# A change to a kernel

A Trainium2 kernel in raw Bass. Each change is traced through the code before it is run; then its result is given, and at the end why.

## The inputs

From the reference program:

~~~python
D_MODEL = 2048
BATCH = 1
SEQ = 256
DEPTH = 1
ATTN_WIDTH = D_MODEL // 2
HEAD_DIM = 64
N_Q_HEADS = ATTN_WIDTH // HEAD_DIM
N_KV_HEADS = 2
GROUP = N_Q_HEADS // N_KV_HEADS
KV_WIDTH = N_KV_HEADS * HEAD_DIM
WINDOW = 128
BLOCK = 128
RNN_WIDTH = D_MODEL - ATTN_WIDTH
RNN_HEAD_DIM = 128
N_RNN_HEADS = RNN_WIDTH // RNN_HEAD_DIM
CHUNK = 64
MIX_WIDTH = ATTN_WIDTH + RNN_WIDTH
D_FF = 4 * D_MODEL
IN_WIDTH = ATTN_WIDTH + 2 * KV_WIDTH + 4 * RNN_WIDTH
SPLITS = tuple(int(s) for s in np.cumsum([ATTN_WIDTH, KV_WIDTH, KV_WIDTH,
                                           RNN_WIDTH, RNN_WIDTH, RNN_WIDTH]))
EPS = 1e-6
DEPTH_2 = 2
MIX = D_MODEL
D_MLA = MIX // 2
D_CONV = MIX - D_MLA
N_HEADS = 8
NOPE_DIM = 128
ROPE_DIM = 64
V_DIM = D_MLA // N_HEADS
QK_DIM = NOPE_DIM + ROPE_DIM
Q_LORA = 512
KV_LORA = 256
ROPE_THETA = 10000.0
Q_BLOCK = 128
CONV_K = 31
IN_COLS = Q_LORA + KV_LORA + ROPE_DIM + D_MLA + 2 * D_CONV + D_CONV
_drawn_inputs = setup_inputs
def setup_inputs(seed=0):
    out = dict(first_inputs(seed))
    for name, value in second_inputs(seed + 1).items():
        if name != "x":
            out[name + "_2"] = value
    return out
def setup_inputs(seed=0):
    import zlib
    import numpy as np
    out = dict(_drawn_inputs(seed))
    spreads = {}
    factors = {'rnn_lb_logits': 8.0,
     'ada_b_2': 4.919,
     'norm_g_2': 3.803,
     'q_lat_g_2': 8.0,
     'kv_lat_g_2': 8.0,
     'q_norm_g_2': 8.0,
     'k_norm_g_2': 8.0,
     'glu_b_2': 8.0,
     'dw_b_2': 8.0,
     'conv_ln_g_2': 5.493,
     'conv_ln_b_2': 8.0,
     'b_pw_2': 8.0}
    for name, (base, spread) in spreads.items():
        noise = np.random.default_rng([zlib.crc32(name.encode()), seed]).standard_normal(out[name].shape)
        drawn = base * np.exp(spread * noise) if base else spread * noise
        out[name] = __import__('jax').numpy.asarray(drawn.astype(out[name].dtype))
    for name, factor in factors.items():
        out[name] = (out[name] * factor).astype(out[name].dtype)
    return out
~~~

## The kernel

This version passes the check below. Parts that the changes do not touch are left out, as marked.

~~~python
from contextlib import ExitStack
import numpy as np
import concourse.bass as bass
from concourse import mybir
F32 = mybir.dt.float32
F32R = mybir.dt.float32r
U32 = mybir.dt.uint32
I32 = mybir.dt.int32
ACT = mybir.ActivationFunctionType
ALU = mybir.AluOpType
AX = mybir.AxisListType
EPS = 1e-6
# ... lines 13 to 28 left out
    at, out = 0, {}
# ... lines 30 to 46 left out
def constants():
# ... lines 48 to 53 left out
    rot = np.zeros((128, 128))
# ... lines 55 to 60 left out
    hotr = np.zeros((128, 32))
# ... lines 62 to 67 left out
    causal = np.concatenate([t - p[None, :], t + 128 - p[None, :], t - p[None, :]], 1)
# ... lines 69 to 72 left out
        tt = np.array([b * 2 * m + m + i for b in range(64 // m) for i in range(m)])[None, :]
# ... lines 74 to 77 left out
    at, out = 0, {}
# ... lines 79 to 104 left out
    at = 2 * sum(OUTPUT, ()).index(g)
# ... lines 106 to 108 left out
        self.e, self.signals, self.passed = e, signals, {}
    def wait_ge(self, name, value):
        if self.passed.get(name, 0) < value:
            self.passed[name] = value
            self.e.wait_ge(self.signals[name], value)
def step(nk):
    return max(2, nk // 2)
class Course:
# ... lines 117 to 120 left out
        self.strands, self.half, self.cut, self.opened, self.pace = [], 0, 0, 0, 99
        self.turn, self.held = 0, None
    def small_bank(self):
        self.turn += 1
        if 4 + self.turn % 4 == self.held:
            self.turn += 1
        return 4 + self.turn % 4
# ... lines 128 to 168 left out
        while any(s in self.strands for s in strands):
# ... lines 170 to 173 left out
        self.pair, self.taken, self.before, self.done = pair, taken, before, first + count
        self.staggered, self.onto = staggered, onto
def weight_course(t):
# ... lines 177 to 231 left out
    group, first, stored, taken, before = {}, 0, 0, 0, {}
    for tensor, g, k0, k1, kts, w, pair in order:
# ... lines 234 to 261 left out
        before[pair] = mark
# ... lines 263 to 278 left out
def tiles(nc, ctx):
# ... lines 280 to 295 left out
    sb(ctx, "HS", [128, 256])
# ... lines 297 to 300 left out
    sb(ctx, "ST", [128, 64])
    sb(ctx, "MODC", [128, 2, 3, 16])
    for i in range(8):
        m[f"PS{i}"] = ctx.enter_context(nc.psum_tensor(f"PS{i}", [128, 512], F32))
    sb(ctx, "VT", [128, 4, 256], align=1024)
# ... lines 306 to 328 left out
    sb(ctx, "COS", [128, 256])
    sb(ctx, "SIN", [128, 256])
# ... lines 331 to 339 left out
        sb(c, "KV", [128, 3, 256])
        with ExitStack() as d:
            with ExitStack() as f:
                sb(f, "QN", [128, 8, 256], align=1024)
                sb(f, "QP", [128, 4, 256])
                sb(f, "KN", [128, 8, 256])
                sb(f, "KP", [128, 4, 256])
# ... lines 347 to 352 left out
            sb(d, "R2", [128, 256])
# ... lines 354 to 356 left out
                sb(f, "QLh", [128, 4, 256], F32R)
                sb(f, "QLl", [128, 4, 256], F32R)
            with ExitStack() as f:
                sb(f, "SQR", [128, 4, 256], align=1024)
            with ExitStack() as f:
                sb(f, "S2", [128, 8, 384], align=1024)
# ... lines 363 to 365 left out
def views(m):
    col, place = columns()[0], constant_places()[0]
    def pk(name):
        a, n = col[name]
        return m["PK"][:, a:a + n]
    def cn(name):
        a, n = place[name]
        return m["CN"][:, a:a + n]
    return pk, cn
def bc_tok(v, n):
    return v.rearrange("p (o t) -> p o t", o=1).broadcast_to([128, n, 256])
def flat(v):
    return v.rearrange("p a b -> p (a b)")
PARTS = (slice(0, 128), slice(128, 384))
# ... lines 380 to 382 left out
def tensor_program(e, m, signals, plan):
    chunks, group = plan
    pe = Queue(e, signals)
    pk, cn = views(m)
    ident, ones = cn("ident"), cn("ones")
    bank = [m[f"PS{i}"] for i in range(8)]
    free = {}
    HTh, HTl, Y, VT = m["HTh"], m["HTl"], m["Y"], m["VT"]
# ... lines 391 to 394 left out
    course = Course(chunks, split, adaptive)
    def small():
        b = course.small_bank()
        if b in free:
            pe.wait_ge(*free[b])
        return b
    def mm(b, c0, c1, lhs, rhs, st, sp, rows=slice(0, 128)):
        return e.matmul(bank[b][rows, c0:c1], lhs, rhs, start=st, stop=sp, skip_group_check=True)
# ... lines 403 to 545 left out
    flags = set()
    def attention():
        QA, KA, VA, S = m["QA"], m["KA"], m["VA"], m["S"]
# ... lines 549 to 595 left out
        free[b] = ("att_part", 1)
# ... lines 597 to 601 left out
        free[b] = ("att_root", 1)
        yield
        yield
    def recurrence():
        KK = m["KK"]
        for hh in range(2):
# ... lines 608 to 611 left out
            qr = flat(m["QR"][:, 4 * hh:4 * hh + 4, :])
# ... lines 613 to 642 left out
    def head_outputs():
        HS, SR = m["HS"], m["S"][:, :, 0:256]
        VR = Y[:, 1, :].rearrange("p (t d) -> p t d", t=2)
        for hh in range(2):
            AD = flat(m["FR"][:, 4 * hh:4 * hh + 4, :]).rearrange("p (g t) -> p g t", g=8)
            for n in range(7):
                for i in range(2 * n, 2 * n + 2) if n < 2 else ():
# ... lines 650 to 654 left out
                    pe.wait_ge(*group["w_in", VALUES[hh]].taken)
                    mm(b, 0, 128, v0, AD[:, 2 * i, :], True, True)
                    mm(b, 128, 256, v0, m["AXX"][:, hh, i, :], False, False)
                    mm(b, 128, 256, v1, AD[:, 2 * i + 1, :], False, True).then_inc(signals["r_head"], 1)
                    free[b] = ("r_out", 4 * hh + i + 1)
                if n == 3:
                    b = small()
                    pe.wait_ge("cn", 16)
# ... lines 663 to 669 left out
                if n == 5:
                    pair = [small(), small()]
                    pe.wait_ge("r_ms", hh + 1)
                    for k in range(2):
                        for i, b in enumerate(pair):
                            at = 32 * i
                            op = mm(b, 256 * k, 256 * k + 256, ident[at:at + 32, at + k:at + k + 1].broadcast_to([32, 128]),
                                    HS[at:at + 32, :], k == 0, k == 1)
                            if k:
                                op.then_inc(signals["r_wide"], 1)
                                free[b] = ("r_unit", 2 * hh + i + 1)
                yield
        for hh in range(2):
            while ("late", hh) not in flags:
                yield
    def attention_half():
        while side_a in course.strands or side_r in course.strands:
# ... lines 687 to 693 left out
    def key_latents(L):
        for n in range(6):
            if n == 1:
                b = small()
                pe.wait_ge("l_sq", 2 * L + 1)
                for i in range(2):
                    op = mm(b, 0, 256, ones, VT[:, i, :], i == 0, i == 1)
                op.then_inc(signals["l_ss"], 1)
                free[b] = ("l_root", 2 * L + 1)
            yield
    def query_latents(L):
        for n in range(6):
# ... lines 706 to 760 stand in the diff
        while ("scores", L) not in flags:
            yield
        for n in range(26):
# ... lines 764 to 770 stand in the diff
                    mm(b, 128, 384, qn[:, 128:256], kn, False, False)
                for k, b in enumerate(pair):
                    rows = slice(64 * k, 64 * k + 64)
                    mm(b, 0, 128, QP[rows, i, 0:128], KP[rows, i, 0:128], False, False)
                for k, b in enumerate(pair):
                    rows = slice(64 * k, 64 * k + 64)
                    mm(b, 128, 384, QP[rows, i, 128:256], KP[rows, i, :], False, True).then_inc(signals["a_score"], 1)
                    free[b] = ("a_in", 8 * L + 2 * i + k + 1)
            if n % 2 == 0 and 6 <= n < 22:
                h = (n - 6) // 2
                b = small()
                pe.wait_ge("a_probs", 8 * L + h + 1)
                for c in range(3):
                    op = e.transpose(bank[b][:, 128 * c:128 * c + 128], S2[:, h, 128 * c:128 * c + 128], ident)
                op.then_inc(signals["a_tp"], 1)
                free[b] = ("a_pt", 8 * L + h + 1)
            if n % 2 == 0 and 8 <= n < 24:
# ... lines 788 to 791 left out
                mm(b, 0, 256, v0, p[:, 0:256], True, False)
                mm(b, 128, 256, v1, p[:, 256:384], False, True).then_inc(signals["a_pv"], 1)
                free[b] = ("a_out", 8 * L + h + 1)
            yield
    def channel_norm(L, taps):
        UG, UV = m["UG"], m["UV"]
        while any(strand in course.strands for strand in taps):
            yield
        for n in range(15):
# ... lines 801 to 806 left out
            if n == 2:
                b = small()
                pe.wait_ge("n_part", 2 * L + 1)
                mm(b, 0, 256, ones, m["R2"][:, :], True, True).then_inc(signals["n_sum"], 1)
# ... lines 811 to 816 left out
            if n == 8:
                b = small()
                pe.wait_ge("n_part", 2 * L + 2)
                mm(b, 0, 256, ones, m["MXB"][:, :], True, True).then_inc(signals["n_ss"], 1)
# ... lines 821 to 828 left out
        free[b] = ("g_col", L + 1)
# ... lines 830 to 879 left out
    for L in range(2):
# ... lines 881 to 885 left out
        course.pace = 1
        products(group[f"w_in2_{L}", GLU_GATES[0]], *hidden, h, cols=4, early=h_early(2 + L))
        course.pace = 99
# ... lines 889 to 908 left out
            products(group[f"w_q_up_{L}", g], tile_of("QLh"), tile_of("QLl"), lambda kt: ("l_l", 2 * L + 2), cols=4)
# ... lines 910 to 929 left out
def vector_program(e, m, signals, plan):
    chunks, group = plan
    dve = Queue(e, signals)
    pk, cn = views(m)
    ident = cn("ident")
    mask_words = cn("masks").bitcast(U32)
    bank = [m[f"PS{i}"] for i in range(8)]
    X, Y, ST, HTh, HTl, VT = m["X"], m["Y"], m["ST"], m["HTh"], m["HTl"], m["VT"]
    MODC, HS, MXB = m["MODC"], m["HS"], m["MXB"]
    col = columns()[0]
    def tt(name, out, a, b, op):
        return e.tensor_tensor(out, a, b, op).then_inc(signals[name], 1)
# ... lines 942 to 958 left out
    course = Course(chunks, split, adaptive)
    def small():
        return bank[course.small_bank()]
# ... lines 962 to 977 left out
    def turn(q):
        gain = pk(("mix_pre", "mlp_pre")[q]) if q < 2 else None
# ... lines 980 to 990 left out
    flags = set()
    def attention():
        S, MX, SM = m["S"], m["MX"], m["SM"]
# ... lines 994 to 1070 left out
    def recurrence():
# ... lines 1072 to 1093 left out
        for hh in range(2):
# ... lines 1095 to 1099 left out
            qr = flat(m["QR"][:, 4 * hh:4 * hh + 4, :])
# ... lines 1101 to 1175 left out
    def head_outputs():
        HS = m["HS"]
        GR = Y[:, 0, :].rearrange("p (h t) -> p h t", h=8)
        for hh in range(2):
            OR = m["FR"][:, 4 * hh:4 * hh + 4, :]
            for n in range(7):
# ... lines 1182 to 1189 left out
                if n == 5:
                    wide = [small(), small()]
# ... lines 1192 to 1207 left out
        while side_a in course.strands or side_r in course.strands:
# ... lines 1209 to 1215 left out
    def rope_tables():
        COS, SIN, KQ = m["COS"], m["SIN"], MXB
# ... lines 1218 to 1239 left out
        for dst, shift in ((COS, 0.25), (SIN, 0.0)):
            e.tensor_scalar(KQ[:, :], SIN[:, :], float(1.0 / (2 * np.pi)), shift, ALU.mult, ALU.add).then_inc(
# ... lines 1242 to 1250 left out
            src = SIN
            for part in parts2pi:
                e.scalar_tensor_tensor(dst[:, :], KQ[:, :], -part, src[:, :], ALU.mult, ALU.add).then_inc(
# ... lines 1254 to 1256 left out
                src = dst
            if shift:
                e.tensor_scalar(dst[:, :], dst[:, :], float(np.pi / 2), None, ALU.add).then_inc(signals["rope_v"], 1)
                if after():
                    yield
            e.tensor_scalar(dst[:, :], dst[:, :], 3.1415925, -3.1415925, ALU.min, ALU.max).then_inc(
# ... lines 1263 to 1266 left out
    def convolution(L, c0):
        UV, UG = m["UV"], m["UG"]
        dw = pk(f"dw_w{L}").rearrange("p (c j) -> p c j", j=31)
# ... lines 1270 to 1274 left out
                    dve.wait_ge(name, 124 * L + n - 3)
                    e.scalar_tensor_tensor(UG[:, c, :], UV[:, c, j:j + 256], dw[:, c, j:j + 1], UG[:, c, :], ALU.mult,
                                           ALU.add).then_inc(signals[name], 1)
            yield
    def key_latents(L):
        KV, R2 = m["KV"], m["R2"]
        for n in range(6):
            if n == 1:
                course.small_bank()
            if n == 2:
                dve.wait_ge("l_root", 2 * L + 1)
                e.reciprocal(R2[:, :], R2[:, :]).then_inc(signals["l_rms"], 1)
            if n == 3:
                dve.wait_ge("l_rms", 2 * L + 1)
                for i in range(2):
                    op = e.scalar_tensor_tensor(KV[:, i, :], KV[:, i, :], pk(f"kv_lat_g{L}")[:, i:i + 1], R2[:, :],
                                                ALU.mult, ALU.mult)
                op.then_inc(signals["l_mul"], 1)
            if n == 5:
                dve.wait_ge("l_h", 2 * L + 1)
# ... lines 1295 to 1370 stand in the diff
        while ("scores", L) not in flags:
            yield
        for n in range(26):
# ... lines 1374 to 1381 stand in the diff
                for i in range(2):
                    e.tensor_reduce(MX[:, i, h:h + 1], S2[:, h, PARTS[i]], AX.X, ALU.min).then_inc(
                        signals["a_top"], 1)
            if n % 2 == 0 and 4 <= n < 20:
                h = (n - 4) // 2
                dve.wait_ge("a_exp", 8 * L + h + 1)
                e.reciprocal(SM[:, :, h:h + 1], SM[:, :, h:h + 1]).then_inc(signals["a_add"], 1)
            if n % 2 and 9 <= n < 25:
                h = (n - 9) // 2
                dve.wait_ge(*group[f"w_in2_{L}", MLA_GATES[h // 4]].taken)
                dve.wait_ge("a_pv", 8 * L + h + 1)
                tt("a_out", MG[:, h, :], values[:, 0:256], MG[:, h, :], ALU.mult)
            if n in (17, 18, 21, 24):
                pair = (17, 18, 21, 24).index(n)
                at = slice(2 * pair, 2 * pair + 2)
                dve.wait_ge("o_h", 4 * L + pair + 1)
                tt("o_l", m["OL"][:, at, :], MG[:, at, :], m["OH"][:, at, :].bitcast(F32), ALU.subtract)
            if n % 4 == 1 and n < 16:
                scores = [small(), small()]
            if n % 2 == 0 and 6 <= n < 22:
                course.small_bank()
# ... lines 1403 to 1405 left out
    def channel_norm(L, taps):
        UG, MU, RV = m["UG"], m["R2"], MXB
        while any(strand in course.strands for strand in taps):
            yield
        for n in range(15):
# ... lines 1411 to 1418 left out
            if n == 9:
                dve.wait_ge("n_root", L + 1)
                e.reciprocal(RV[:, :], RV[:, :]).then_inc(signals["n_ms"], 1)
# ... lines 1422 to 1436 left out
    def gates(L):
# ... lines 1438 to 1440 left out
        e.scalar_tensor_tensor(ST[:, 0:16], MODC[:, L, 1, :], 1.0, pk(f"norm_g{L}"), ALU.add, ALU.mult).then_inc(
# ... lines 1442 to 1445 left out
    def gained(r, n, cg, i):
        cols = slice(512 * cg, 512 * cg + 512)
        dve.wait_ge("gain", 16 * (2 + cg if r else 1))
        dve.wait_ge("y_sq", 8 * r + 2 * cg + i + 1)
        src = Y[:, i, cols] if r and cg < 2 else bank[2 * n.pair + i][:, :]
        tt("y_gain", Y[:, i, cols], src, UR[1] if r else m["GB1"][:, cols], ALU.mult)
# ... lines 1452 to 1456 left out
    def updated(i, *cs):
        for c in cs:
            x, y = X[:, i, 512 * c:512 * c + 512], Y[:, i, 512 * c:512 * c + 512]
            e.scalar_tensor_tensor(x, y, ST[:, 42 + i:43 + i], x, ALU.mult, ALU.add).then_inc(signals["x_up"], 1)
# ... lines 1461 to 1464 left out
        updated(0, 2, 3)
        row_norm(r, n, 1)
        updated(1, 0, 1, 2)
        row_sum(54, 1, 44, 4, "x_sq", 8 * r + 8)
        updated(1, 3)
        row_rstd(54)
        scaled(0, 0, 1)
        row_sum(55, 1, 48, 4, "x_sq", 8 * r + 12)
        row_rstd(55)
        scaled(1, 0, 1)
# ... lines 1475 to 1481 stand in the diff
        e.scalar_tensor_tensor(Y[:, 0, at], X[:, 0, at], 1.0, X[:, 0, at], ALU.mult, ALU.mult,
                               accum_out=ST[:, 44 + c:45 + c]).then_inc(signals["x_sq"], 1)
    row_sum(54, 2, 44, 2, "x_sq", 4)
    row_rstd(54, 2)
    for c in range(2):
        scaled(0, c)
        scaled(1, c)
    course.start(turn(0))
    course.cut_ahead(1)
# ... lines 1491 to 1498 left out
    def added(g):
        n, part = group["w_in", g], mix_tile(m, g)
        for i in range(2):
            dve.wait_ge("joint_low", 2 * JOINT.index(g) + i + 1)
            tt("joint_sum", part[:, i, :], bank[2 * n.pair + i][:, 0:256], part[:, i, :], ALU.add)
# ... lines 1504 to 1585 left out
    for L in range(2):
# ... lines 1587 to 1598 left out
        UV, UG = m["UV"], m["UG"]
# ... lines 1600 to 1623 left out
        course.pace = 1
        course.group(group[f"w_in2_{L}", GLU_GATES[0]])
        course.pace = 99
# ... lines 1627 to 1661 left out
        before = None
# ... lines 1663 to 1670 left out
        for g in range(2):
# ... lines 1672 to 1680 left out
            op.then_inc(signals["taken"], 1)
# ... lines 1682 to 1712 left out
def scalar_program(e, m, signals, plan, t):
    chunks, group = plan
    act = Queue(e, signals)
    pk, cn = views(m)
    bank = [m[f"PS{i}"] for i in range(8)]
    X, Y, ST, HTh, HTl, VT = m["X"], m["Y"], m["ST"], m["HTh"], m["HTl"], m["VT"]
    MODC, HS, MXB = m["MODC"], m["HS"], m["MXB"]
    def split(j, i, k0, nk, w, final):
        act.wait_ge(f"raw{i % NRAW}", 16 * (i // NRAW + 1))
        if j >= NHL:
            act.wait_ge("half_done", j - NHL + 1)
        e.activation(m[f"WH{j % NHL}"][:, 0:nk * w], m[f"RAW{i % NRAW}"][:, k0 * w:(k0 + nk) * w],
                     ACT.Copy).then_inc(signals["high"], 1)
    def adaptive(i):
        pass
    course = Course(chunks, split, adaptive)
# ... lines 1729 to 1735 stand in the diff
        e.activation(ST[:, slot:slot + width], ST[:, slot:slot + width], ACT.Sqrt, scale=1.0 / 2048.0,
                     bias=EPS_COL).then_inc(signals["root"], 1)
    def root_table():
        e.activation(ST[:, 63:64], ST[:, 62:63], ACT.Sqrt)
    def turn(q):
        L = q - 2
        if q < 2:
            act.wait_ge("pk", 16)
            gain = pk(("mix_pre", "mlp_pre")[q])
        else:
            act.wait_ge("gc", L + 1)
            act.wait_ge("ada_col", 3 * L + 2)
        for kt in range(16):
            b = small()
            act.wait_ge("turned", 16 * q + kt + 1)
            if q < 2:
                e.activation(HTh[:, kt, :], b[:, 0:256], ACT.Copy, scale=gain[:, kt:kt + 1]).then_inc(
                    signals["ht_h"], 1)
            else:
                e.activation(HTh[:, kt, :], b[:, 0:256], ACT.Identity, scale=ST[:, kt:kt + 1],
                             bias=MODC[:, L, 0, kt:kt + 1])
                if kt >= 4:
                    act.wait_ge("ht_l", 16 * q + kt - 3)
                e.activation(VT[:, kt % 4, :], b[:, 0:256], ACT.Identity, scale=ST[:, kt:kt + 1],
                             bias=MODC[:, L, 0, kt:kt + 1]).then_inc(signals["ht_v"], 1)
            if kt % (4 if q == 1 else 2) == (3 if q == 1 else 1):
                yield
    flags = set()
    def attention():
        S, MX, SM, OA = m["S"], m["MX"], m["SM"], m["QA"]
        PT = Y[:, 0, 0:1536].rearrange("p (a b) -> p a b", a=4)
        for g in range(2):
            while ("query", g) not in flags:
                yield
            for n in range(-2, 25):
# ... lines 1771 to 1799 left out
                if 14 <= n < 22:
                    turned = small()
# ... lines 1802 to 1866 left out
    def head_outputs():
        HS, SR = m["HS"], m["S"][:, :, 0:256]
# ... lines 1869 to 1894 left out
    def attention_half():
        while side_a in course.strands or side_r in course.strands:
# ... lines 1897 to 1899 left out
        e.dma_start(m["CB"][:, :], t["c"].broadcast_to([128, 2048])).then_inc(signals["c"], 16)
        for i in (0, 4):
            act.wait_ge("att_out", i + 4)
            e.activation(m["AH"][:, i:i + 4, :], m["QA"][:, i:i + 4, :], ACT.Copy).then_inc(signals["mix_h"], 1)
# ... lines 1904 to 1910 left out
    def rope_tables():
# ... lines 1912 to 1914 left out
        e.activation(m["COS"][:, :], m["COS"][:, :], ACT.Sin)
        e.activation(m["SIN"][:, :], m["SIN"][:, :], ACT.Sin).then_inc(signals["rope_t"], 2)
    def convolution(L, c0):
        UV, UG = m["UV"], m["UG"]
        dw = pk(f"dw_w{L}").rearrange("p (c j) -> p c j", j=31)
        for turn_ in course.tap_steps(L, c0):
            for c in range(c0, c0 + 4) if turn_[0] == 0 else ():
                if c0:
                    act.wait_ge(*group[f"w_in2_{L}", GLU_VALUES[1]].taken)
                else:
                    act.wait_ge("glu", 2 * L + c // 2 + 1)
                e.activation(UG[:, c, :], UV[:, c, 0:256], ACT.Identity, scale=dw[:, c, 0:1],
                             bias=pk(f"dw_b{L}")[:, c:c + 1]).then_inc(signals[f"taps{c0 // 4}"], 1)
            yield
    def key_latents(L):
        KV, R2 = m["KV"], m["R2"]
        for n in range(6):
            if n == 0:
                act.wait_ge(*group[f"w_in2_{L}", KV_LATENT].taken)
                e.activation(VT[:, 0:2, :], KV[:, 0:2, :], ACT.Square).then_inc(signals["l_sq"], 1)
            if n == 1:
                b = small()
            if n == 2:
                act.wait_ge("l_ss", 2 * L + 1)
                act.wait_ge("g_out", 16 * L + 16)
                e.activation(R2[:, :], b[:, 0:256], ACT.Sqrt, scale=1.0 / 256.0, bias=EPS_COL).then_inc(
                    signals["l_root"], 1)
            if n == 4:
                act.wait_ge("l_mul", 2 * L + 1)
# ... lines 1944 to 2004 stand in the diff
        PT = flat(VT[:, :, :])[:, 0:768].rearrange("p (a b) -> p a b", a=2)
        while ("scores", L) not in flags:
            yield
        for n in range(26):
            if n % 2 and 7 <= n < 23:
                h = (n - 7) // 2
                act.wait_ge("a_tp", 8 * L + h + 1)
                if h >= 2:
                    act.wait_ge("a_pv", 8 * L + h - 1)
                e.activation(PT[:, h % 2, :], turned[:, 0:384], ACT.Copy).then_inc(signals["a_pt"], 1)
            if n % 2 and 5 <= n < 21:
                h = (n - 5) // 2
                act.wait_ge("a_add", 8 * L + h + 1)
                for i in range(2):
                    op = e.activation(S2[:, h, PARTS[i]], S2[:, h, PARTS[i]], ACT.Copy, scale=SM[:, i, h:h + 1])
                op.then_inc(signals["a_probs"], 1)
            if n % 2 and 3 <= n < 19:
                h = (n - 3) // 2
                act.wait_ge("a_top", 16 * L + 2 * h + 2)
                for i in range(2):
                    op = e.activation(S2[:, h, PARTS[i]], S2[:, h, PARTS[i]], ACT.Exp, scale=-1.0,
                                      bias=MX[:, i, h:h + 1], accum_out=SM[:, i, h:h + 1])
                op.then_inc(signals["a_exp"], 1)
            if n in (16, 17, 20, 24):
                pair = (16, 17, 20, 24).index(n)
                at = slice(2 * pair, 2 * pair + 2)
                act.wait_ge("a_score", 8 * L + 8)
                act.wait_ge("a_out", 8 * L + 2 * pair + 2)
                e.activation(m["OH"][:, at, :], MG[:, at, :], ACT.Copy).then_inc(signals["o_h"], 1)
# ... lines 2034 to 2036 left out
            if n % 2 == 0 and 6 <= n < 22:
                turned = small()
# ... lines 2039 to 2041 left out
    def channel_norm(L, taps):
        UG, UV = m["UG"], m["UV"]
        while any(strand in course.strands for strand in taps):
            yield
        for n in range(15):
            if n == 1:
                act.wait_ge("n_sum", 2 * L + 1)
                act.wait_ge("l_h", 2 * L + 2)
                e.activation(m["R2"][:, :], b[:, 0:256], ACT.Copy).then_inc(signals["n_part"], 1)
            if n == 7:
                act.wait_ge("n_ss", 2 * L + 1)
                act.wait_ge("n_scale", 4 * L)
                act.wait_ge("rope_t", 2)
# ... lines 2055 to 2064 left out
            for f in (2 * n - 20,) if 10 <= n < 14 else ():
                act.wait_ge("n_scale", 4 * L + f // 2 + 1)
                for i in (f, f + 1):
                    op = e.activation(UG[:, i, :], UG[:, i, :], ACT.Silu, scale=pk(f"ln_g{L}")[:, i:i + 1],
                                      bias=pk(f"ln_b{L}")[:, i:i + 1])
# ... lines 2070 to 2084 left out
    def store_T(n, dst, func=ACT.Copy, scale=1.0):
# ... lines 2086 to 2095 left out
    def store_biased(n, dst, func, bias):
        act.wait_ge("half_done", n.done)
        for f in range(4):
            op = e.activation(dst(f), bank[2 * n.pair + f // 2][:, 256 * (f % 2):256 * (f % 2) + 256], func,
                              bias=bias[:, f:f + 1])
# ... lines 2101 to 2104 left out
        e.activation(junk, src, ACT.Square, accum_out=ST[:, 32 + 4 * i + cg:33 + 4 * i + cg]).then_inc(
            signals["y_sq"], 1)
    def row_square(r, i, c):
        at = slice(512 * c, 512 * c + 512)
# ... lines 2109 to 2134 left out
        at = slice(1024 * c, 1024 * c + 1024)
# ... lines 2136 to 2144 left out
    QA, KA, FR, QR = m["QA"], m["KA"], m["FR"], m["QR"]
# ... lines 2146 to 2306 left out
    for L in range(2):
# ... lines 2308 to 2313 left out
        UV, UG, QN, QP, KN, KV, V2 = (m[k] for k in ("UV", "UG", "QN", "QP", "KN", "KV", "V2"))
# ... lines 2315 to 2325 left out
        course.pace = 1
        conv_gate(GLU_GATES[0], 0)
        course.pace = 99
# ... lines 2329 to 2409 left out
    chunks, group = plan
# ... lines 2411 to 2445 left out
        signals = {name: ctx.enter_context(nc.semaphore(name)) for name in SIGNALS}
# ... lines 2447 to 2475 left out
def kernel(**inputs):
# ... lines 2477 to 2481 left out
    heads = np.concatenate([np.concatenate([r(64) + 64 * j, r(64) + 64 * (j + 8)]) for j in range(8)])
# ... lines 2483 to 2498 left out
    rope = np.concatenate([192 * h + 128 + r(64) for h in range(8)])
    kn = np.concatenate([256 * h + r(128) for h in range(8)])
# ... lines 2501 to 2507 left out
    pk = np.zeros((128, ncol), np.float32)
    def put(name, v):
        at, n = col[name]
# ... lines 2511 to 2550 left out
~~~

## The check

Each version is built for the chip and then run in the instruction-level simulator with its race detector on. The run must end, and the outputs must be finite and agree with the reference within bounds. A version can fail by a data race, a semaphore race, a deadlock, NaN or inf, wrong values, a read of memory that it has not written, or a refusal by the build. The simulator fills memory that was never written with NaN and refuses most reads of bytes that still belong to an earlier tile.

## Change 1, to the kernel above

~~~diff
--- before.py
+++ after.py
@@ -706,55 +706,81 @@
             if n == 1:
                 b = small()
                 pe.wait_ge("l_sq", 2 * L + 2)
-                for i in range(4):
-                    op = mm(b, 0, 256, ones, VT[:, i, :], i == 0, i == 3)
+                for t in range(2):
+                    for i in range(4):
+                        op = mm(b, 2 * t, 2 * t + 2, VT[:, i, 128 * t:128 * t + 128], ones[:, 0:2], t == 0 and i == 0,
+                                i == 3)
                 op.then_inc(signals["l_ss"], 1)
                 free[b] = ("l_root", 2 * L + 2)
             yield
     def heads(L):
         QP, KV, HS, SQR = m["QP"], m["KV"], m["HS"], m["SQR"]
-        for u, rope, turns in ((2 * L, 1, 1), (2 * L + 1, 4, 5)):
-            while u % 2 and ("queries", L) not in flags:
-                yield
-            for n in range(11):
-                if n == 1:
-                    b = small()
-                    course.held = b
-                    pe.wait_ge("q_rope_sq", u + 1)
+        for n in range(11):
+            if n == 1:
+                b = small()
+                course.held = b
+                pe.wait_ge("q_rope_sq", 2 * L + 1)
+                for i in range(4):
+                    op = mm(b, 0, 256, cn("half0"), SQR[:, 0, :], True, False, slice(32 * i, 32 * i + 32))
+                op.then_inc(signals["h_rope_sum"], 1)
+            if 1 <= n < 5:
+                pe.wait_ge("h_sq", 8 * L + n)
+                for k, h in enumerate((n - 1, n + 3)):
+                    at, r = 32 * (h // 2), h % 2
+                    op = mm(b, 0, 256, cn("hot2")[:, 1 - r:33 - r], VT[:, 2 * ((n - 1) % 2) + k, :], False, r == 1,
+                            slice(at, at + 32))
+                op.then_inc(signals["h_sum"], 1)
+                free[b] = ("h_root", 2 * L + 1)
+            if n == 2:
+                r = small()
+                pe.wait_ge("h_gain", 2 * L + 1)
+                mm(r, 0, 256, cn("rot"), KV[:, 2, :], True, True).then_inc(signals["h_rot"], 1)
+                free[r] = ("h_sin", 5 * L + 1)
+            if n == 5:
+                course.held = None
+            if n in (6, 8):
+                pair = [small(), small()]
+                pe.wait_ge("h_ms", 3 * L + 1)
+                for k in range(2):
+                    for i, r in enumerate(pair, n - 6):
+                        at = 32 * i
+                        op = mm(r, 256 * k, 256 * k + 256, ident[at:at + 32, at + k:at + k + 1].broadcast_to([32, 128]),
+                                HS[at:at + 32, :], k == 0, k == 1)
+                        if k:
+                            op.then_inc(signals["h_wide"], 1)
+                            free[r] = ("h_apply", 4 * L + i + 1)
+            yield
+        while ("queries", L) not in flags:
+            yield
+        for n in range(7):
+            if n == 1:
+                b = small()
+                course.held = b
+                pe.wait_ge("q_rope_sq", 2 * L + 2)
+                for t in range(2):
                     for i in range(4):
-                        op = mm(b, 0, 256, cn("hotr" if u % 2 else "half0"), SQR[:, i if u % 2 else 0, :], True, False,
-                                slice(32 * i, 32 * i + 32))
-                    op.then_inc(signals["h_rope_sum"], 1)
-                if 1 <= n < 5:
-                    pe.wait_ge("h_sq", 4 * u + n)
+                        op = mm(b, 8 * t + 2 * i, 8 * t + 2 * i + 2, SQR[:, i, 128 * t:128 * t + 128],
+                                cn("hotr")[:, 0:2], t == 0 and i == 0, False)
+                op.then_inc(signals["h_rope_sum"], 1)
+            if 1 <= n < 5:
+                pe.wait_ge("h_sq", 8 * L + 4 + n)
+                for t in range(2):
                     for k, h in enumerate((n - 1, n + 3)):
-                        at, r = 32 * (h // 2), h % 2
-                        op = mm(b, 0, 256, cn("hot2")[:, 1 - r:33 - r], VT[:, 2 * ((n - 1) % 2) + k, :], False, r == 1,
-                                slice(at, at + 32))
-                    op.then_inc(signals["h_sum"], 1)
-                    free[b] = ("h_root", u + 1)
-                for i in range(2 * n - 4, min(2 * n - 2, rope)) if n in (2, 3) else ():
-                    r = small()
-                    pe.wait_ge("h_gain", u + 1)
-                    mm(r, 0, 256, cn("rot"), QP[:, i, :] if u % 2 else KV[:, 2, :], True, True).then_inc(
-                        signals["h_rot"], 1)
-                    free[r] = ("h_sin", 5 * L + turns - rope + i + 1)
-                if n == 5:
-                    course.held = None
-                if n in (6, 8):
-                    pair = [small(), small()]
-                    pe.wait_ge("h_ms", u + 1)
-                    for k in range(2):
-                        for i, r in enumerate(pair, n - 6):
-                            at = 32 * i
-                            op = mm(r, 256 * k, 256 * k + 256, ident[at:at + 32, at + k:at + k + 1].broadcast_to([32, 128]),
-                                    HS[at:at + 32, :], k == 0, k == 1)
-                            if k:
-                                op.then_inc(signals["h_wide"], 1)
-                                free[r] = ("h_apply", 4 * u + i + 1)
-                if u % 2 and n == 8:
-                    flags.add(("scores", L))
-                yield
+                        at, r = 8 * t + 2 * (h // 2), h % 2
+                        op = mm(b, at, at + 2, VT[:, 2 * ((n - 1) % 2) + k, 128 * t:128 * t + 128],
+                                cn("hot2")[:, 1 - r:3 - r], False, r == 1)
+                op.then_inc(signals["h_sum"], 1)
+                free[b] = ("h_root", 2 * L + 2)
+            for i in range(2 * n - 4, 2 * n - 2) if n in (2, 3) else ():
+                r = small()
+                pe.wait_ge("h_gain", 2 * L + 2)
+                mm(r, 0, 256, cn("rot"), QP[:, i, :], True, True).then_inc(signals["h_rot"], 1)
+                free[r] = ("h_sin", 5 * L + 1 + i + 1)
+            if n == 5:
+                course.held = None
+            if n == 6:
+                flags.add(("scores", L))
+            yield
     def attend(L):
         QN, QP, KN, KP, V2, S2 = m["QN"], m["QP"], m["KN"], m["KP"], m["V2"], m["S2"]
         PT = flat(VT[:, :, :])[:, 0:768].rearrange("p (a b) -> p a b", a=2)
@@ -764,7 +790,8 @@
             if n % 4 == 1 and n < 16:
                 i = n // 4
                 pair = [small(), small()]
-                pe.wait_ge("h_apply", 8 * L + 4 + i + 1)
+                pe.wait_ge("h_apply", 4 * L + i + 1)
+                pe.wait_ge("h_rope", 4 * L + 4)
                 for k, b in enumerate(pair):
                     qn, kn = QN[:, 2 * i + k, :], KN[:, 2 * i + k, :]
                     mm(b, 0, 128, qn[:, 0:128], kn[:, 0:128], True, False)
@@ -1295,76 +1322,92 @@
                 tt("l_l", m["KVl"][:, :, :], KV[:, 0:2, :], m["KVh"][:, :, :].bitcast(F32), ALU.subtract)
             yield
     def query_latents(L):
-        QL, R2 = m["QN"][:, 0:4, :], m["R2"]
+        QL = m["QN"][:, 0:4, :]
         for n in range(6):
             if n == 1:
                 course.small_bank()
+            if n in (2, 3):
+                dve.wait_ge("l_h", 2 * L + 2)
+                for i in (2 * n - 4, 2 * n - 3):
+                    op = e.scalar_tensor_tensor(m["QLl"][:, i, :], QL[:, i, :], pk(f"q_lat_g{L}")[:, i:i + 1],
+                                                m["QLh"][:, i, :].bitcast(F32), ALU.mult, ALU.subtract)
+                if n == 3:
+                    op.then_inc(signals["l_l"], 1)
+            yield
+    def heads(L):
+        KV, HS, SQR, COS, SIN, QP = m["KV"], m["HS"], m["SQR"], m["COS"], m["SIN"], m["QP"]
+        KR, KG, RQ = KV[:, 2, :], ST[:, 56 + L:57 + L], ST[:, 16:32]
+        for n in range(11):
+            if n == 1:
+                course.held = course.small_bank()
+                dve.wait_ge("q_rope_sq", 2 * L + 1)
+                e.tensor_tensor(KG, pk(f"kn{L}"), pk(f"qn{L}"), ALU.mult)
+                e.tensor_scalar(KR, KR, pk(f"kr{L}"), None, ALU.mult).then_inc(signals["h_gain"], 1)
+            if n == 3:
+                dve.wait_ge("rope_t", 2)
+                dve.wait_ge("h_rope_sum", 2 * L + 1)
+                dve.wait_ge("h_rot", 5 * L + 1)
+                tt("h_sin", SQR[:, 1, :], turned[:, 0:256], SIN[:, :], ALU.mult)
             if n == 2:
-                dve.wait_ge("l_root", 2 * L + 2)
-                e.reciprocal(R2[:, :], R2[:, :]).then_inc(signals["l_rms"], 1)
-            if n == 3:
-                dve.wait_ge("l_rms", 2 * L + 2)
-                for i in range(4):
-                    op = e.scalar_tensor_tensor(QL[:, i, :], QL[:, i, :], pk(f"q_lat_g{L}")[:, i:i + 1], R2[:, :],
-                                                ALU.mult, ALU.mult)
-                op.then_inc(signals["l_mul"], 1)
+                turned = small()
+            if n == 4:
+                dve.wait_ge("h_rot", 5 * L + 1)
+                tt("h_rope", KR, KR, COS[:, :], ALU.mult)
             if n == 5:
-                dve.wait_ge("l_h", 2 * L + 2)
-                tt("l_l", m["QLl"][:, :, :], QL, m["QLh"][:, :, :].bitcast(F32), ALU.subtract)
-            yield
-    def heads(L):
-        KV, HS, SQR, COS, SIN = m["KV"], m["HS"], m["SQR"], m["COS"], m["SIN"]
-        for u, rope, turns in ((2 * L, 1, 1), (2 * L + 1, 4, 5)):
-            while u % 2 and ("queries", L) not in flags:
-                yield
-            heads_, parts, wide_gain = ((m["QN"], m["QP"], pk(f"qn{L}")) if u % 2 else
-                                        (m["KN"], m["KP"], pk(f"kn{L}")))
-            dst, gain, spare = ((m["QP"][:, :, :], pk(f"qr{L}"), SQR) if u % 2 else
-                                (KV[:, 2:3, :], pk(f"kr{L}"), SQR[:, 1:2, :]))
-            turned = []
-            for n in range(11):
-                if n == 1:
-                    course.held = course.small_bank()
-                    dve.wait_ge("q_rope_sq", u + 1)
-                    e.tensor_scalar(dst, dst, gain, None, ALU.mult).then_inc(signals["h_gain"], 1)
-                if n in (3, 4):
-                    for i in range(2 * n - 6, min(2 * n - 4, rope)):
-                        dve.wait_ge("rope_t", 2)
-                        dve.wait_ge("h_rope_sum", u + 1)
-                        dve.wait_ge("h_rot", 5 * L + turns - rope + i + 1)
-                        tt("h_sin", spare[:, i, :], turned[i][:, 0:256], SIN[:, :], ALU.mult)
-                for i in range(2 * n - 4, min(2 * n - 2, rope)) if n in (2, 3) else ():
-                    turned.append(small())
-                if n == 4:
-                    dve.wait_ge("h_rot", 5 * L + turns)
-                    tt("h_rope", dst, dst, bc_tok(COS[:, :], rope), ALU.mult)
-                if n == 5:
-                    course.held = None
-                    dve.wait_ge("h_rope", 2 * u + 1)
-                    dve.wait_ge("h_sin", 5 * L + turns)
-                    tt("h_rope", dst, dst, spare[:, 0:rope, :], ALU.add)
-                    dve.wait_ge("h_root", u + 1)
-                    e.reciprocal(HS[:, :], HS[:, :]).then_inc(signals["h_ms"], 1)
-                if n == 9:
-                    wide = late
-                if n >= 7:
-                    i = n - 7
-                    dve.wait_ge("h_wide", 4 * u + i + 1)
-                    dve.wait_ge("h_rope", 2 * u + 2)
-                    n2 = flat(heads_[:, 2 * i:2 * i + 2, :])
-                    e.scalar_tensor_tensor(n2, n2, wide_gain, wide[i % 2][:, :], ALU.mult, ALU.mult)
-                    for lo in (0, 64):
-                        src = m["QP"][:, i, :] if u % 2 else KV[:, 2, :]
-                        op = e.tensor_tensor(parts[lo:lo + 64, i, :], src[lo:lo + 64, :],
-                                             wide[i % 2][lo:lo + 64, 4 * lo:4 * lo + 256], ALU.mult)
-                    op.then_inc(signals["h_apply"], 1)
-                if n == 6:
-                    wide = [small(), small()]
-                if n == 8:
-                    late = [small(), small()]
-                if u % 2 and n == 8:
-                    flags.add(("scores", L))
-                yield
+                course.held = None
+                dve.wait_ge("h_rope", 4 * L + 1)
+                dve.wait_ge("h_sin", 5 * L + 1)
+                tt("h_rope", KR, KR, SQR[:, 1, :], ALU.add)
+                dve.wait_ge("h_root", 2 * L + 1)
+                e.reciprocal(HS[:, :], HS[:, :]).then_inc(signals["h_ms"], 1)
+            if n == 9:
+                wide = late
+            if n >= 7:
+                i = n - 7
+                dve.wait_ge("h_wide", 4 * L + i + 1)
+                dve.wait_ge("h_rope", 4 * L + 2)
+                dve.wait_ge("h_gain", 2 * L + 1)
+                n2 = flat(m["KN"][:, 2 * i:2 * i + 2, :])
+                e.scalar_tensor_tensor(n2, n2, KG, wide[i % 2][:, :], ALU.mult, ALU.mult)
+                for lo in (0, 64):
+                    op = e.tensor_tensor(m["KP"][lo:lo + 64, i, :], KV[lo:lo + 64, 2, :],
+                                         wide[i % 2][lo:lo + 64, 4 * lo:4 * lo + 256], ALU.mult)
+                op.then_inc(signals["h_apply"], 1)
+            if n == 6:
+                wide = [small(), small()]
+            if n == 8:
+                late = [small(), small()]
+            yield
+        while ("queries", L) not in flags:
+            yield
+        turned = []
+        for n in range(7):
+            if n == 1:
+                course.held = course.small_bank()
+                dve.wait_ge("q_rope_sq", 2 * L + 2)
+                e.tensor_scalar(QP[:, :, :], QP[:, :, :], pk(f"qr{L}"), None, ALU.mult).then_inc(signals["h_gain"], 1)
+            if n in (3, 4):
+                for i in (2 * n - 6, 2 * n - 5):
+                    dve.wait_ge("h_rope_sum", 2 * L + 2)
+                    dve.wait_ge("h_rot", 5 * L + 1 + i + 1)
+                    tt("h_sin", SQR[:, i, :], turned[i][:, 0:256], SIN[:, :], ALU.mult)
+            if n in (2, 3):
+                turned += [small(), small()]
+            if n == 4:
+                dve.wait_ge("h_rot", 5 * L + 5)
+                tt("h_rope", QP[:, :, :], QP[:, :, :], bc_tok(COS[:, :], 4), ALU.mult)
+            if n == 5:
+                course.held = None
+                dve.wait_ge("h_rope", 4 * L + 3)
+                dve.wait_ge("h_sin", 5 * L + 5)
+                tt("h_rope", QP[:, :, :], QP[:, :, :], SQR[:, :, :], ALU.add)
+                dve.wait_ge("h_root", 2 * L + 2)
+                e.reciprocal(RQ, RQ).then_inc(signals["h_ms"], 1)
+            if n == 6:
+                dve.wait_ge("h_ms", 3 * L + 2)
+                e.tensor_scalar(RQ, RQ, -1.0, None, ALU.mult).then_inc(signals["h_ms"], 1)
+                flags.add(("scores", L))
+            yield
     def attend(L):
         S2, MX, SM = m["S2"], m["MX2"], m["SM2"]
         MG = Y[:, 0, :].rearrange("p (h t) -> p h t", h=8)
@@ -1374,8 +1417,12 @@
             for k in range(2) if n < 17 and n % 4 == 2 else ():
                 h = n // 2 - 1 + k
                 dve.wait_ge("a_score", 8 * L + h + 1)
-                e.scalar_tensor_tensor(S2[:, h, :], scores[k][:, 0:384], -1.0, cn("causal"), ALU.mult, ALU.add).then_inc(
-                    signals["a_in"], 1)
+                dve.wait_ge("h_ms", 3 * L + 3)
+                for i in range(2):
+                    op = e.scalar_tensor_tensor(S2[:, h, PARTS[i]], scores[k][:, PARTS[i]],
+                                                ST[:, 16 + 8 * i + h:17 + 8 * i + h], cn("causal")[:, PARTS[i]],
+                                                ALU.mult, ALU.add)
+                op.then_inc(signals["a_in"], 1)
             if n < 17 and n % 4 in (2, 3):
                 h = n // 2 - 1 + n % 2
                 dve.wait_ge("a_in", 8 * L + h + 1)
@@ -1475,7 +1522,7 @@
     UR = [flat(VT[:, 2 * i:2 * i + 2, :]) for i in range(2)]
     e.memset(ST[:, 62:63], 1.0).then_inc(signals["warm"], 1)
     e.memset(ST[:, 61:62], EPS).then_inc(signals["warm"], 1)
-    e.memset(ST[:, 60:61], EPS * 192.0).then_inc(signals["warm"], 1)
+    e.memset(ST[:, 60:61], EPS * EPS * 192.0).then_inc(signals["warm"], 1)
     for c, name in enumerate(("x0", "x0b")):
         at = slice(1024 * c, 1024 * c + 1024)
         dve.wait_ge(name, 16)
@@ -1729,7 +1776,7 @@
     def small():
         return bank[course.small_bank()]
     rows = [0]
-    EPS_COL, EPS_HEADS = ST[:, 61:62], ST[:, 60:61]
+    EPS_COL, EPS_SQUARE = ST[:, 61:62], ST[:, 60:61]
     def row_root(slot, width=1):
         rows[0] += 1
         act.wait_ge("mean", rows[0])
@@ -1944,61 +1991,80 @@
                 e.activation(m["KVh"][:, :, :], KV[:, 0:2, :], ACT.Copy).then_inc(signals["l_h"], 1)
             yield
     def query_latents(L):
-        QL, R2 = m["QN"][:, 0:4, :], m["R2"]
+        QL = m["QN"][:, 0:4, :]
         for n in range(6):
             if n == 0:
                 act.wait_ge("joint_sum", 2 * joint_index(Q_LATENT[1], L) + 2)
                 act.wait_ge("l_ss", 2 * L + 1)
                 e.activation(VT[:, 0:4, :], QL, ACT.Square).then_inc(signals["l_sq"], 1)
+                for i in range(4):
+                    op = e.activation(m["QLh"][:, i, :], QL[:, i, :], ACT.Copy, scale=pk(f"q_lat_g{L}")[:, i:i + 1])
+                op.then_inc(signals["l_h"], 1)
             if n == 1:
                 b = small()
             if n == 2:
                 act.wait_ge("l_ss", 2 * L + 2)
-                act.wait_ge("l_mul", 2 * L + 1)
-                e.activation(R2[:, :], b[:, 0:256], ACT.Sqrt, scale=1.0 / 512.0, bias=EPS_COL).then_inc(
-                    signals["l_root"], 1)
-            if n == 4:
-                act.wait_ge("l_mul", 2 * L + 2)
-                e.activation(m["QLh"][:, :, :], QL, ACT.Copy).then_inc(signals["l_h"], 1)
+                act.wait_ge("h_root", 2 * L)
+                e.activation(ST[:, 40:42], b[:, 0:4:2], ACT.Identity, scale=EPS * 192.0 / 512.0,
+                             bias=EPS_SQUARE).then_inc(signals["l_root"], 1)
             yield
     def heads(L):
         QP, KV, HS, SQR = m["QP"], m["KV"], m["HS"], m["SQR"]
-        for u, rope in ((2 * L, 1), (2 * L + 1, 4)):
-            while u % 2 and ("queries", L) not in flags:
-                yield
-            for n in range(11):
-                if n == 0 and u % 2:
-                    act.wait_ge(*group[f"w_q_up_{L}", 2].taken)
-                    act.wait_ge("h_apply", 4 * u)
-                    e.activation(SQR[:, :, :], QP[:, :, :], ACT.Square).then_inc(signals["q_rope_sq"], 1)
-                if n == 0 and u % 2 == 0:
-                    act.wait_ge(*group[f"w_kv_up_{L}", 3].taken)
-                    act.wait_ge("l_ss", 2 * L + 2)
-                    e.activation(SQR[:, 0, :], KV[:, 2, :], ACT.Square).then_inc(signals["q_rope_sq"], 1)
-                if n < 4:
-                    if n >= 2 or u % 2:
-                        act.wait_ge("h_sum", 4 * u + n - 1)
-                    e.activation(VT[:, 2 * (n % 2):2 * (n % 2) + 2, :],
-                                 m["QN" if u % 2 else "KN"][:, n:n + 5:4, :], ACT.Square).then_inc(
-                        signals["h_sq"], 1)
-                if n == 1:
-                    at = course.small_bank()
-                    course.held = at
-                for i in range(2 * n - 4, min(2 * n - 2, rope)) if n in (2, 3) else ():
-                    course.small_bank()
-                if n == 5:
-                    course.held = None
-                    act.wait_ge("h_sum", 4 * u + 4)
-                    act.wait_ge("h_wide", 4 * u)
-                    act.wait_ge("r_wide", 4)
-                    e.activation(HS[:, :], bank[at][:, 0:256], ACT.Sqrt, scale=1.0 if u % 2 else 1.0 / 192.0,
-                                 bias=EPS_HEADS if u % 2 else EPS_COL).then_inc(signals["h_root"], 1)
-                if n in (6, 8):
-                    course.small_bank()
-                    course.small_bank()
-                if u % 2 and n == 8:
-                    flags.add(("scores", L))
-                yield
+        for n in range(11):
+            if n == 0:
+                act.wait_ge(*group[f"w_kv_up_{L}", 3].taken)
+                act.wait_ge("l_ss", 2 * L + 2)
+                e.activation(SQR[:, 0, :], KV[:, 2, :], ACT.Square).then_inc(signals["q_rope_sq"], 1)
+            if n < 4:
+                if n >= 2:
+                    act.wait_ge("h_sum", 8 * L + n - 1)
+                e.activation(VT[:, 2 * (n % 2):2 * (n % 2) + 2, :], m["KN"][:, n:n + 5:4, :], ACT.Square).then_inc(
+                    signals["h_sq"], 1)
+            if n == 1:
+                at = course.small_bank()
+                course.held = at
+            if n == 2:
+                course.small_bank()
+            if n == 5:
+                course.held = None
+                act.wait_ge("h_sum", 8 * L + 4)
+                act.wait_ge("h_wide", 4 * L)
+                act.wait_ge("r_wide", 4)
+                e.activation(HS[:, :], bank[at][:, 0:256], ACT.Sqrt, scale=1.0 / 192.0, bias=EPS_COL).then_inc(
+                    signals["h_root"], 1)
+            if n in (6, 8):
+                course.small_bank()
+                course.small_bank()
+            yield
+        while ("queries", L) not in flags:
+            yield
+        for n in range(7):
+            if n == 0:
+                act.wait_ge(*group[f"w_q_up_{L}", 2].taken)
+                act.wait_ge("h_apply", 4 * L + 4)
+                e.activation(SQR[:, :, :], QP[:, :, :], ACT.Square).then_inc(signals["q_rope_sq"], 1)
+            if n < 4:
+                act.wait_ge("h_sum", 8 * L + 4 + n - 1)
+                e.activation(VT[:, 2 * (n % 2):2 * (n % 2) + 2, :], m["QN"][:, n:n + 5:4, :], ACT.Square).then_inc(
+                    signals["h_sq"], 1)
+            if n == 1:
+                at = course.small_bank()
+                course.held = at
+            if n in (2, 3):
+                course.small_bank()
+                course.small_bank()
+            if n == 5:
+                course.held = None
+                act.wait_ge("h_sum", 8 * L + 8)
+                act.wait_ge("a_in", 8 * L)
+                act.wait_ge("l_root", 2 * L + 2)
+                for t in range(2):
+                    op = e.activation(ST[:, 16 + 8 * t:24 + 8 * t], bank[at][:, 8 * t:8 * t + 8], ACT.Sqrt,
+                                      bias=ST[:, 40 + t:41 + t])
+                op.then_inc(signals["h_root"], 1)
+            if n == 6:
+                flags.add(("scores", L))
+            yield
     def attend(L):
         S2, MX, SM = m["S2"], m["MX2"], m["SM2"]
         MG = Y[:, 0, :].rearrange("p (h t) -> p h t", h=8)
~~~

### Trace

1. The hunks in order.
 - PE `query_latents`: column sums into bank columns 0:4, `l_ss`.
 - PE `heads`: `u` loop split into 11 key trips and 7 query trips. Query sums land token-major in columns 0:16; query `h_wide` and its matmuls are gone.
 - PE `attend`: waits become `h_apply` 4L+i+1 and `h_rope` 4L+4.
 - DVE `query_latents`: the reciprocal (`l_rms`) and multiply (`l_mul`) are removed; QLl is formed by two passes.
 - DVE `heads`: KG in ST column 56+L, RQ in ST 16:32, `h_ms` raised three times per L.
 - DVE `attend`: the scale -1.0 becomes ST columns 16+8i+h, after `h_ms` 3L+3.
 - Memset of ST 60 becomes EPS²·192.
 - ACT: rename; `query_latents` writes QLh scaled at n=0 and ST 40:42 at n=2; `heads` is split and roots go to ST 16:32.

2. PE latent sums. For t=0, i=0 the start flag clears the bank bits; t=0 writes columns 0:2 and t=1 writes 2:4. The Trainium skill's PSUM page says a matmul without the first flag overwrites where the bit is clear and adds where it is set. So t=1, i=0 overwrites and i=1..3 add. Output is [128, 2] with token on partitions. ACT reads `b[:, 0:4:2]`, columns 0 and 2, into ST 40:42: shapes [128,2] on both sides. All operands are legal.

3. PE query sums. The rope matmuls write 8t+2i to 8t+2i+2, covering 0:16, start only at t=0, i=0. The head matmuls write `at` = 8t+2(h//2): for n=1, h=0 and h=4 give columns 0 and 4; for n=4, h=3 and 7 give 2 and 6, plus 8 for t=1. Each adds to a written column, with `hot2[:, 1-r:3-r]` choosing the parity. ACT reads 8t:8t+8. Every column read was written.

4. Does the arithmetic still hold? The unnormalised latent scales the query by the inverse latent rms. The root is sqrt(ss + EPS·192·lss/512 + EPS²·192), which equals the old root multiplied by that latent rms. The reciprocal then carries both. The negation replaces the -1.0 of the old scores. The key side takes KG = kn·qn on the non-rope part, and qr stays on QP. The product is the same apart from rounding.

5. Counts of the changed signals, per L. `h_sum`: 4 key and 4 query, 8; waits 8L+n-1, 8L+4+n-1, 8L+8 match. `h_rope`: 2 and 2; waits 4L+1, 4L+2, 4L+3, 4L+4 match. `h_ms`: 1, then 2; waits 3L+1, 3L+2, 3L+3 match. `h_apply` and `h_wide`: 4 each; `4L+i+1` matches. `h_rot`: 1 and 4; 5L+5 matches. `l_root`, `l_h`, `l_l`, `l_ss`: two each, as before.

6. VT reuse in the query trips. ACT at n=0 waits `h_sum` 8L+3, which is the key trip that last read VT 0:2; n=1 waits 8L+4 for VT 2:4. This closes. SQR is rewritten after `h_apply` 4L+4, past every key read of SQR by DVE. KG is written just before the instruction that raises `h_gain` on the same DVE, and its reader waits `h_gain` 2L+1. This closes too.

7. ST 16:32: ACT writes after `a_in` 8L, so the previous layer's score reads are over. DVE takes the reciprocal after `h_root` 2L+2, negates after `h_ms` 3L+2. ST 40:42 is rewritten only after `h_root` 2L, with `l_root` 2L+2 waited by its reader. Whether other users of these ST columns overlap is partly in left-out lines.

8. The removed block in DVE `query_latents` carried two increments: `op.then_inc(signals["l_mul"], 1)` and the reciprocal's `then_inc(signals["l_rms"], 1)`. Who still counts on them? The untouched DVE `key_latents` has at n=2 `e.reciprocal(R2[:, :], R2[:, :]).then_inc(signals["l_rms"], 1)` and at n=3 `dve.wait_ge("l_rms", 2 * L + 1)`.
 - L=0: one increment, `l_rms` = 1, wait 1: passes. Before the change the query side then raised it to 2; now it stays at 1.
 - L=1: the reciprocal raises it to 2, and the wait asks for 2·1+1 = 3. No instruction in the new `query_latents` raises it.

9. Could the query side of L=1 supply the third? Its new body raises only `l_l` on DVE, `l_sq`, `l_h`, `l_root` on ACT and `l_ss` on PE. The old waits `l_rms` 2L+2 in the query and 2L+1 in the key fit exactly two increments per layer, so a hidden third source would contradict the passing counts. The wrapper `wait_ge` skips a wait only when `passed` already holds that value; the largest passed is 1, so the wait is emitted. DVE's queue stops there.

10. The same holds on ACT: `key_latents` n=4 keeps `act.wait_ge("l_mul", 2 * L + 1)`, 3 for L=1, while `l_mul` is raised once per layer by the key multiply and reaches at most 2. Even that second increment stands behind DVE's blocked wait. ACT and PE stop as well.

11. Anything earlier? QLh is now written at n=0, after `joint_sum` and `l_ss`, with its readers on PE behind `l_l` 2L+2. DVE's QLl pass waits `l_h` 2L+2. Slot sharing of QLh with other buffers is in left-out lines, and no printed line shows an overlap in layer 0.

12. Weighing: the layer 0 path closes on the printed lines. The unreachable count of 3 on `l_rms` in layer 1 is met on every schedule, with `l_mul` behind it. The expected result is a run that stops in the second layer's key latents; a race in unseen lines is only a possibility.

Verdict before the run: it deadlocks (chance of passing: 3 in 100).

### Result

The version deadlocked.

~~~text
DeadlockException: Deadlock detected!
simulate(): machine quiescent with 50 timeline(s) still parked — deadlock:
  core 0 I-15128: parked on SemWait { wait: SyncWait { sync_type: semaphore, id: 208, ant_name: Some("l_rms"), wait_mode: sem_ge_imm, wait_value: Some(3), wait_reg: None }, receive_overhead_ns: 7 }
  core 0 I-18458: parked on SemWait { wait: SyncWait { sync_type: semaphore, id: 210, ant_name: Some("l_mul"), wait_mode: sem_ge_imm, wait_value: Some(3), wait_reg: None }, receive_overhead_ns: 8 }
  core 0 I-19647: parked on SemWait { wait: SyncWait { sync_type: semaphore, id: 117, ant_name: Some("split"), wait_mode: sem_ge_imm, wait_value: Some(538), wait_reg: None }, receive_overhead_ns: 0 }
[cut]
~~~

## Trying a fix

Steps 8 to 10 found it: I-15128 is DVE's `l_rms` wait for 3 and I-18458 ACT's `l_mul` wait for 3, both in `key_latents` at L=1. With one increment per layer left, both key waits must ask for L + 1.

~~~diff
--- before.py
+++ after.py
@@ -1313,5 +1313,5 @@
                 e.reciprocal(R2[:, :], R2[:, :]).then_inc(signals["l_rms"], 1)
             if n == 3:
-                dve.wait_ge("l_rms", 2 * L + 1)
+                dve.wait_ge("l_rms", L + 1)
                 for i in range(2):
                     op = e.scalar_tensor_tensor(KV[:, i, :], KV[:, i, :], pk(f"kv_lat_g{L}")[:, i:i + 1], R2[:, :],
@@ -1988,5 +1988,5 @@
                     signals["l_root"], 1)
             if n == 4:
-                act.wait_ge("l_mul", 2 * L + 1)
+                act.wait_ge("l_mul", L + 1)
                 e.activation(m["KVh"][:, :, :], KV[:, 0:2, :], ACT.Copy).then_inc(signals["l_h"], 1)
             yield
~~~

The key side raises `l_rms` and `l_mul` to L + 1 just before each wait, so 1 and 2 are reached and order the same instructions as before. Remaining risks are a further reader of either count in left-out lines, and the query's `l_h`, now raised at n=0: should that strand overlap the key strand, DVE's wait for `l_h` 2L+1 could pass early. The second layer and the final values are also untested, but passing is likelier. Chance of passing: 77 in 100.

The patched version passed the check.

The run confirms the cure: both layers end with values within bounds and no race reported; no chip ran it. The counts keep the same producer and consumer pairs, so no order is added and nothing of the change is given up. The two hunks were not run apart. The forecast's early `l_h` pass guessed at how left-out lines order the strands; the check reported no such race.

## Why change 1 failed

A `wait_ge` passes only if enough increments arrive; the rule follows from the code and the parked waits. Before the change the query-side increments supplied the missing counts, so two per layer fitted both waits. A chip would stop too: the Trainium skill's page on debugging hangs lists unsatisfiable semaphore waits as a cause of hangs. The failing version was not run on a chip.

The trace in hindsight. Steps 8 and 10 decided it, and their counts hold. One sentence of step 4 is false: leaving the latent unnormalised multiplies the query by the latent rms, not by its inverse. The root given there is right, and its reciprocal removes that factor, so the conclusion of step 4 stands. Step 9 excluded an unprinted third increment from the old counts, and the message confirms that. Steps 7 and 11 left open the other users of the `ST` columns and the slot sharing of `QLh`, which the printed lines do not settle. The patched version keeps those accesses and passes, so the simulator found no fault in them; for the chip this stays open.

To carry over. When a change deletes an instruction that increments a semaphore, recount every remaining wait on that name for each layer, including waits in functions the diff does not touch. The first layer can pass while the second asks for an increment that no longer exists.
